# A change to a kernel

A Trainium2 kernel in raw Bass. Each change is traced through the code before it is run; then its result is given, and at the end why.

## The inputs

From the reference program:

~~~python
D_MODEL = 1024
BATCH = 1
SEQ = 256
DEPTH = 1
DEC_BATCH = 8
DEC_SEQ = 1
PAST_LEN = 1024
PAGE_SIZE = 128
CONV_WIDTH = D_MODEL // 4
CONV_K = 3
ATTN_HEAD_DIM = 64
ATTN_HEADS = (D_MODEL - CONV_WIDTH) // ATTN_HEAD_DIM
ATTN_WIDTH = ATTN_HEADS * ATTN_HEAD_DIM
D_MIX = CONV_WIDTH + ATTN_WIDTH
D_IN_PROJ = 3 * CONV_WIDTH + 3 * ATTN_WIDTH
DILATED_PATTERNS = ((128, 1), (512, 4), (2048, 16))
WINDOW_MAX = max(w for w, _ in DILATED_PATTERNS)
ATTN_SCALE = 1.0 / math.sqrt(ATTN_HEAD_DIM)
N_BUCKETS = 32
MAX_DISTANCE = WINDOW_MAX
MEM_TOKENS = 256
MEM_HEADS = 4
MEM_HEAD_DIM = D_MODEL // MEM_HEADS
MEM_WIDTH = MEM_HEADS * MEM_HEAD_DIM
MEM_SCALE = 1.0 / math.sqrt(MEM_HEAD_DIM)
N_EXPERTS = 32
TOP_K = 4
D_FF = D_MODEL
SWIGLU_LIMIT = 7.0
SWIGLU_ALPHA = 1.702
EXPERT_BLOCK = 128
LN_EPS = 1e-5
DEEPNORM_ALPHA = (2 * DEPTH) ** 0.25
DEEPNORM_BETA = (8 * DEPTH) ** -0.25
NEG_INF = -1e30
kernel_name = 'hymba_conv_dilated_attn_moe_decoder_step'
~~~

The reference program's inputs, by name, type and shape:

~~~text
x_prompt: float32 [1, 256, 1024]
x_sample: float32 [8, 1, 1024]
mem_prompt: float32 [1, 256, 1024]
cache_win_k: float32 [1, 8, 1024, 12, 64]
cache_win_v: float32 [1, 8, 1024, 12, 64]
state_conv: float32 [1, 8, 2, 256]
cache_mem_k: float32 [1, 8, 256, 4, 256]
cache_mem_v: float32 [1, 8, 256, 4, 256]
rel_bias_table: float32 [32, 12]
w_in: float32 [1, 1024, 3072]
w_conv: float32 [1, 3, 256]
w_out: float32 [1, 1024, 1024]
ln1_g: float32 [1, 1024]
ln1_b: float32 [1, 1024]
w_mem_q: float32 [1, 1024, 1024]
w_mem_k: float32 [1, 1024, 1024]
w_mem_v: float32 [1, 1024, 1024]
w_mem_o: float32 [1, 1024, 1024]
ln2_g: float32 [1, 1024]
ln2_b: float32 [1, 1024]
w_router: float32 [1, 1024, 32]
b_router: float32 [1, 32]
w_gate_up: float32 [1, 32, 1024, 2048]
b_gate_up: float32 [1, 32, 2048]
w_down: float32 [1, 32, 1024, 1024]
b_down: float32 [1, 32, 1024]
ln3_g: float32 [1, 1024]
ln3_b: float32 [1, 1024]
~~~

## The kernel

This version passes the check below. Parts that the changes do not touch are left out, as marked.

~~~python
import math
from contextlib import ExitStack
import numpy as np
import concourse.bass as bass
from concourse import mybir
F32 = mybir.dt.float32
BF16 = mybir.dt.bfloat16
F32R = mybir.dt.float32r
I32 = mybir.dt.int32
ALU = mybir.AluOpType
ACT = mybir.ActivationFunctionType
AX = mybir.AxisListType
P = 128
D = 1024
DC = D // P
NP_ = 256
NS = 8
T = NP_ + NS
TCH = [(0, P), (P, P), (2 * P, NS)]
CW = 256
H = 12
E = 64
AW = H * E
# ... lines 24 to 26 left out
MT = 256
NX = 32
# ... lines 29 to 35 left out
RING = 12
SHIFTS = 16
# ... lines 38 to 44 left out
GB0, GC0, HH0, Q0, K0, V0 = 0, 2, 4, 6, 12, 18
# ... lines 46 to 76 left out
        at[k] = (off, v.shape[1])
        off += v.shape[1]
    return np.concatenate(list(parts.values()), 1).astype(np.float32), at
# ... lines 80 to 86 stand in the diff
    s += [("wout", i) for i in range(4)] + [("wmq", i) for i in range(4)]
    for i in MEM_PAIRS:
        s += [("mqb", i), ("mk", 2 * i), ("mk", 2 * i + 1)]
    s += [("mv", b) for b in range(NS)] + [("wmo", i) for i in range(4)]
    return s
# ... lines 92 to 97 stand in the diff
ROUND = 4 * PER_EXPERT
def decoder_layer(nc, x_prompt, x_sample, mem_prompt, cache_win_k, cache_win_v, state_conv, cache_mem_k,
                  cache_mem_v, rel_bias_table, w_in, w_conv, w_out, ln1_g, ln1_b, w_mem_q, w_mem_k, w_mem_v,
                  w_mem_o, ln2_g, ln2_b, w_router, b_router, w_gate_up, b_gate_up, w_down, b_down, ln3_g,
                  ln3_b, const, y_prompt, y_sample, o_wk, o_wv, o_conv, o_mk, o_mv, o_sk, o_sv, o_sconv):
    ctx = ExitStack()
# ... lines 104 to 117 stand in the diff
        psf = ps[:, :, :].rearrange("p b n -> p (b n)")
        scratch_bias = nc.dram_tensor("scratch_bias", [H, SHIFTS, 384], F32, kind="Internal").ap()
        scratch_q = nc.dram_tensor("scratch_q", [NS, AW], F32, kind="Internal").ap()
        scratch_mq = nc.dram_tensor("scratch_mq", [NS, D], F32, kind="Internal").ap()
        scratch_self = nc.dram_tensor("scratch_self", [NS, H], F32, kind="Internal").ap()
        top = [0]
        def region(n):
            a = top[0]
            top[0] += n
            return a
        def view(a, *dims):
            n = int(np.prod(dims))
            v = arena[:, a:a + n] if a < ARENA else late[:, a - ARENA:a - ARENA + n]
            if len(dims) == 2:
                return v.rearrange("p (a b) -> p a b", a=dims[0])
            if len(dims) == 3:
                return v.rearrange("p (a b c) -> p a b c", a=dims[0], b=dims[1])
            return v
        a_const = region(NCONST)
        cst = view(a_const, NCONST)
        def con(name):
            a, n = CONST_AT[name]
            return cst[:, a:a + n]
        ident = con("ident")
# ... lines 142 to 150 left out
        xT = view(a_xT, DC, T)
        a_xh = region(3 * D)
        xh = view(a_xh, 3, D)
        a_bgu = region(2 * D)
        bgu3 = view(a_bgu, D).bitcast(BF16)
        xs3 = view(a_bgu + D, D // 2).bitcast(BF16)
        a_proj = region(24 * T)
        proj = view(a_proj, 24, T)
        mqT = view(a_proj + Q0 * T, DC, T)
        ks_nat = view(a_proj, AW)
        vs_nat = view(a_proj + AW, AW)
        knat = view(a_proj + V0 * T, 2, AW)
        a_mix = region(DC * T)
        mixT = view(a_mix, DC, T)
        a_memT = region(DC * MT)
        memT = view(a_memT, DC, MT)
        memkT = view(a_memT, DC, MT)
        memk_nat = view(a_xh, 2, D)
        qs_nat = view(a_xh + 2 * D, D)
        a_ss = region(200)
        ssc = view(a_ss, 200)
        assert top[0] <= ARENA, (top[0], ARENA)
# ... lines 173 to 195 stand in the diff
        par = tiny(6 + 4 * DC)
        wc = par[:, 0:6].rearrange("p (k c) -> p k c", k=3)
        gcol, bcol = ([par[:, 6 + DC * (2 * i + j):6 + DC * (2 * i + j) + DC] for i in range(2)] for j in range(2))
        par_rows = view(a_xh + D + 384, P)
# ... lines 200 to 204 left out
        tab = tiny(H)
        tab8 = tiny(NS * H)
# ... lines 207 to 211 left out
        dself = tiny(H)
# ... lines 213 to 237 left out
        lgt, gtm, eqm, cum, posm, gat, rex = (view(m2 + 96 * i, 3, NX) for i in (0, 1, 2, 3, 5, 6, 7))
        msk = view(m2 + 384, 48).bitcast(BF16).rearrange("p (t e) -> p t e", t=3)
        lgTs = view(m2 + 768, T)
        top8 = view(m2 + 768 + T, 3, 8)
# ... lines 242 to 249 stand in the diff
        s_ident = sem("s_ident")
        s_x0 = sem("s_x0")
        s_par = sem("s_par")
# ... lines 253 to 258 left out
        s_zero = sem("s_zero")
        s_xT = sem("s_xT")
        s_xT_out = sem("s_xT_out")
        s_mT = sem("s_mT")
        s_mT_out = sem("s_mT_out")
        s_xhi = sem("s_xhi")
        s_xlo = sem("s_xlo")
        s_whi = sem("s_whi")
        s_wlo = sem("s_wlo")
        s_wused = sem("s_wused")
        s_bgu = sem("s_bgu")
        s_bcut = sem("s_bcut")
        s_brest = sem("s_brest")
# ... lines 272 to 275 left out
        s_bt = sem("s_bt")
        s_bt_out = sem("s_bt_out")
        s_bscr = sem("s_bscr")
# ... lines 279 to 284 stand in the diff
        s_ka = sem("s_ka")
        s_mr = sem("s_mr")
# ... lines 287 to 293 stand in the diff
        s_ex = sem("s_ex")
        s_pn = sem("s_pn")
# ... lines 296 to 299 left out
        s_kq = sem("s_kq")
# ... lines 301 to 315 left out
        s_selfd = sem("s_selfd")
# ... lines 317 to 361 left out
        def loads(n):
            return {"wk": 3, "wv": 3, "qb": 0, "mqb": 0}.get(STREAM[n][0], 1)
        def landed_at(n):
            return 16 * sum(loads(m) for m in range(n % RING, n + 1, RING))
        LBASE = [16 * sum(loads(m) for m in range(s, NPRE, RING)) for s in range(RING)]
        def arrived(eng, key):
# ... lines 368 to 374 stand in the diff
            eng.wait_ge(landed[n % RING], landed_at(n))
        def slot(key):
            return ring[:, AT[key] % RING, :]
        def quarters(key):
            return slot(key).rearrange("p (k n) -> p k n", k=4)
        def halves(key):
            return slot(key).rearrange("p (k n) -> p k n", k=2)
        DENSE = ["win"] * 6 + ["wmv"] * 2 + ["wmk"] * 2 + ["wout"] * 2 + ["wmq"] * 2 + ["wmo"] * 2
        GROUP0 = {w: DENSE.index(w) for w in ("win", "wmv", "wmk", "wout", "wmq", "wmo")}
        TILE0 = {"win": 0, "wmv": 24, "wmk": 28, "wout": 32, "wmq": 40, "wmo": 48}
        def reader_done(eng, n):
            what, i = STREAM[n]
            if what == "xp":
                eng.wait_ge(s_xT, DC)
# ... lines 389 to 395 stand in the diff
                else:
                    per = 2 if what in ("wmv", "wmk") else 4
                    eng.wait_ge(s_dn, TILE0[what] + per * (i // 2 + 1))
            elif what == "qb":
                eng.wait_ge(s_kq, 2 * i + 2)
            elif what == "wk":
                eng.wait_ge(s_kr, i + 1)
            elif what == "mqb":
                by_dve, by_pool = ([o.index(b) for b in (2 * i, 2 * i + 1) if b in o] for o in (BY_DVE, BY_POOL))
                if by_dve:
                    eng.wait_ge(s_kr2, max(by_dve) + 1)
                if by_pool:
                    eng.wait_ge(s_kq, NS + max(by_pool) + 1)
            elif what == "mk":
                if i in BY_ACT:
                    eng.wait_ge(s_ka, BY_ACT.index(i) + 1)
                else:
                    summed = BY_DVE + tuple(b for b in BY_POOL if b not in BY_ACT)
                    eng.wait_ge(s_kr2, summed.index(i) + 1)
            else:
                eng.wait_ge(s_sav, i // 4 + 1 + (2 if what == "mv" else 0))
        def expert_slot(m):
            m %= ESLOTS
            return extra[m] if m < 4 else ring[:, (NPRE + m - 4) % RING, :]
        def expert_landed(m):
            m %= ESLOTS
            return landed_extra[m] if m < 4 else landed[(NPRE + m - 4) % RING]
# ... lines 423 to 428 stand in the diff
            if p % 4 == 3:
                eng.wait_ge(s_dn, p + 1)
            else:
                eng.wait_ge(s_wused, 3 * (p // 4) + p % 4 + 1)
        WPIECES = 2 * 12
# ... lines 434 to 439 left out
        def _(sp):
            sp.dma_start(ident, const[:, 0:P]).then_inc(s_ident, 16)
            for j in range(2):
# ... lines 443 to 445 left out
                if j == 0:
                    sp.dma_start(xh[0:NS, 2, :], x_sample.rearrange("b s d -> (b s) d")).then_inc(s_ident, 16)
            sp.dma_start(cst[:, P:NCONST], const[:, P:NCONST]).then_inc(s_const, 16)
            sp.dma_start(tab[0:NX, :], rel_bias_table).then_inc(s_const, 16)
            sp.dma_start(xh[0:2 * NS, 0, 0:CW], state_conv[0].rearrange("b k c -> (b k) c")).then_inc(s_const, 16)
            for n, (what, i) in enumerate(STREAM):
# ... lines 452 to 465 left out
                elif what in ("wk", "wv"):
# ... lines 467 to 471 left out
                    sp.dma_start(two[:, 1, 0:AW], c[896:PAST]).then_inc(done, 16)
# ... lines 473 to 475 left out
            def item_load(e0, m):
                e, i = e0 + m // PER_EXPERT, m % PER_EXPERT
                dst, done = expert_slot(m), expert_landed(m)
                if i < 8:
                    src = gate_rows[bass.ds(e, 1), i * P:(i + 1) * P, :].rearrange("a p n -> (a p) n")
                    sp.dma_start(dst, src).then_inc(done, 16)
                else:
                    src = down_rows[bass.ds(e, 1), (i - 8) * 2 * P:(i - 7) * 2 * P, :].rearrange(
                        "a (k p) n -> p (a k) n", p=P)
                    sp.dma_start(dst.rearrange("p (k n) -> p k n", k=2), src).then_inc(done, 16)
# ... lines 486 to 524 left out
            for t in (LORDER[1], LORDER[0], LORDER[2]):
# ... lines 526 to 529 left out
                if t < 2:
                    sp.dma_start(yp[:, t, :], yo[:, t, :]).then_inc(s_yst, 16)
                else:
                    sp.dma_start(y_sample.rearrange("b s d -> (b s) d"), yo[0:NS, 2, :]).then_inc(s_yst, 16)
# ... lines 534 to 538 left out
        def _(pool):
            nc.gpsimd.memset(tab[NX:NX + 1, :], 1.0).then_inc(s_zero, 1)
            pool.wait_ge(s_zero, 1)
            nc.gpsimd.memset(xs3, 0.0).then_inc(s_xz, 1)
            pool.wait_ge(s_xz, 1)
            pool.wait_ge(s_const, 48)
            nc.gpsimd.tensor_copy(tab8[0:NX + 1, :].rearrange("p (b h) -> p b h", b=NS),
                                  tab[0:NX + 1, :].unsqueeze(1).broadcast_to((NX + 1, NS, H))).then_inc(s_zero, 1)
            pool.dma_start(par_rows[0:6, :], w_conv[0].rearrange("k (c p) -> (k c) p", p=P)).then_inc(s_par, 16)
            for i, v in enumerate((ln1_g, ln1_b, ln2_g, ln2_b)):
                pool.dma_start(par_rows[6 + DC * i:6 + DC * i + DC, :], v[0].rearrange("(c p) -> c p", p=P)).then_inc(
                    s_par, 16)
            with nc.allow_non_contiguous_dma(reason="one router bias per row"):
                pool.dma_start(brc[0:NX, :], b_router[0].rearrange("(e a) -> e a", a=1)).then_inc(s_par, 16)
            for i in range(3):
                pool.dma_start(bgu_f[NX * i:NX * i + NX, :], b_gate_up[0]).then_inc(s_bgu, 16)
            pool.dma_start(o_sconv[0, :, 0, :], state_conv[0, :, 1, :]).then_inc(s_stored, 16)
# ... lines 556 to 561 stand in the diff
                dst = ring[:, n % RING, 0:2 * width].rearrange("p (b n) -> p b n", b=2)
                pool.dma_start(dst, src[2 * i:2 * i + 2].unsqueeze(0).broadcast_to((P, 2, width))).then_inc(
                    done, 16)
            def products(kq, kk, width, b):
                arrived(pool, (kq, b // 2))
                arrived(pool, (kk, b))
                q = slot((kq, b // 2))[:, (b % 2) * width:(b % 2 + 1) * width]
                k = halves((kk, b))[:, :, 0:width]
                nc.gpsimd.tensor_tensor(k, k, q.unsqueeze(1).broadcast_to((P, 2, width)), ALU.mult).then_inc(
                    s_kq, 1)
# ... lines 572 to 582 stand in the diff
            pool.dma_start(rows(o_wk), knat).then_inc(s_kvst, 16)
            pool.dma_start(flat(o_sk), ks_nat[0:NS, :]).then_inc(s_kvst, 16)
            pool.dma_start(flat(o_sv), vs_nat[0:NS, :]).then_inc(s_kvst, 16)
# ... lines 586 to 591 left out
            pool.wait_ge(s_selfd, 1)
            pool.dma_start(scratch_self, dself[0:NS, :]).then_inc(s_selfw, 16)
# ... lines 594 to 596 left out
                    s_selfw, 16)
            mrows = lambda o: o[0, 0].rearrange("m h e -> m (h e)").rearrange("(k p) n -> p k n", p=P)
# ... lines 599 to 605 stand in the diff
                spread("mqb", scratch_mq, D, i, s_mq[i])
            for b in BY_POOL:
                products("mqb", "mk", D, b)
# ... lines 609 to 611 left out
            pool.dma_start(g3[:, 0, :], ln3_g.broadcast_to((P, D))).then_inc(s_g3, 16)
            pool.dma_start(g3[:, 1, :], ln3_b.broadcast_to((P, D))).then_inc(s_g3, 16)
            pool.wait_ge(s_yz, 1)
            pool.dma_start(yb[0:NX], b_down[0].rearrange("e (h n) -> e h n", h=2)).then_inc(s_first, 16)
            for t in range(2):
                pool.wait_ge(s_x2b, t + 1)
                nc.gpsimd.tensor_tensor(x3[:, t, 2, :], rest[:, t, :], x3[:, t, 1, :], ALU.subtract).then_inc(s_x3, 1)
# ... lines 619 to 621 left out
            nc.gpsimd.tensor_tensor(y1, y1, g3[:, 0, :], ALU.mult).then_inc(s_y1, 1)
            pool.wait_ge(s_y1, 1)
            nc.gpsimd.tensor_tensor(y1, y1, g3[:, 1, :], ALU.add).then_inc(s_y1, 1)
        @block.scalar
# ... lines 626 to 636 stand in the diff
            def high_part(p):
                if p >= WPIECES:
                    return
                if p % 2 == 0:
                    arrived(act, ("win", p // 2))
                if p >= 2:
                    piece_used(act, p - 2)
                nc.scalar.copy(w_hi[p % 2], win_piece(p)).then_inc(s_whi, 1)
            high_part(0)
            for g in range(6):
                for p in range(4 * g, 4 * g + 4):
                    high_part(p + 1)
# ... lines 649 to 664 stand in the diff
                parts = ((0, 256), (256, 512)) if wide_ else ((0, 128), (128, 384))
                for c, (a, z) in enumerate(parts):
                    src = ps[:, 4 + b, a:z] if wide_ else lg[:, b, a:z]
                    nc.scalar.activation(lg[:, b, a:z], src, ACT.Exp, bias=nm[:, b, c:c + 1],
                                         accum_out=sm[:, b, c:c + 1]).then_inc(s_ex, 1)
            def pt_out(h, n):
# ... lines 671 to 673 left out
                nc.scalar.copy(pt[:, h % 2, 0:n], ps[:, 6, 0:n]).then_inc(s_pt_out, 1)
            def av_out(h):
                act.wait_ge(s_av, h + 1)
                r = E * (h % 2)
                nc.scalar.copy(mixT[r:r + E, 2 + h // 2, 0:NP_], ps[r:r + E, 7, 0:NP_]).then_inc(s_av_out, 1)
            for step in range(H + 2):
# ... lines 680 to 686 left out
                if f is not None and f % 2 == 1:
                    g = f // 2
                    for m in range(2):
                        n = 24 + 2 * g + m
                        dst = (memv if g < 2 else memk_nat)[:, m, 512 * (g % 2):512 * (g % 2) + 512]
                        dense_out(n, dst, 512)
            def sample_exp(k, n, own_score):
# ... lines 694 to 696 left out
                if own_score:
                    nc.scalar.activation(es[0:n, 256:257], ssm[0:n, 0:1], ACT.Exp,
                                         bias=ssm[0:n, 2:3]).then_inc(s_sex, 1)
            def sample_av_out(k, width):
                for g in range(2):
                    act.wait_ge(s_sav, 2 * k + g + 1)
                    nc.scalar.copy(avs[:, g, 0:width], psf[:, 2048 + 1024 * g:2048 + 1024 * g + width]).then_inc(
                        s_sav_out, 1)
            def layer_norm(k):
                for t, (_, n) in enumerate(TCH):
# ... lines 707 to 709 left out
                    nc.scalar.activation(xh[0:n, t, :], psf[0:n, 512 * ROWB[t]:512 * ROWB[t] + D], ACT.Identity,
                                         bias=mv[0:n, t, 1:2], scale=rstd[0:n, t, 1:2]).then_inc(s_xh, 1)
# ... lines 712 to 757 left out
            for t, (_, n) in enumerate(TCH):
# ... lines 759 to 762 left out
                nc.scalar.copy(x3[:, t, 0, :] if t < 2 else xs3[0:n, :], psf[0:n, 512 * b:512 * b + D]).then_inc(
# ... lines 764 to 775 left out
            nc.scalar.copy(xTe, ps[:, 6:8, :].rearrange("p b (c n) -> p (b c) n", n=P)).then_inc(e_gx_out, 1)
            def pair(it, last=False):
                for a in range(2):
                    act.wait_ge(e_g2, 2 * it + (a + 1))
                    nc.scalar.activation(sg_, g2, ACT.Sigmoid, scale=1.702).then_inc(e_sig, 1)
                    if a == 1 and not last:
                        act.wait_ge(e_gx, it + 2)
                        nc.scalar.copy(xTe, ps[:, 6:8, :].rearrange("p b (c n) -> p (b c) n", n=P)).then_inc(
                            e_gx_out, 1)
                    act.wait_ge(e_at, 2 * it + (a + 2))
                    nc.scalar.copy(actT, ps[:, 2, :].rearrange("p (q n) -> p q n", q=4)).then_inc(e_at_out, 1)
                act.wait_ge(e_dn, 2 * it + 2)
                if last:
                    nc.scalar.copy(yb[:, 0, :], ps[:, 4, :]).then_inc(e_yb, 1)
                else:
                    nc.scalar.copy(yb, ps[:, 4:6, :]).then_inc(e_yb, 1)
# ... lines 792 to 796 left out
        def _(dve):
            own = [0]
            def link(ins):
                own[0] += 1
                ins.then_inc(dve_own, 1)
                dve.wait_ge(dve_own, own[0])
            dve.wait_ge(s_const, 48)
            def low_parts(p0, p1):
                for p in range(p0, p1):
# ... lines 806 to 825 stand in the diff
            nc.vector.tensor_copy(bself[0:NS * H, :], ps[0:NS * H, 5, 32:33]).then_inc(s_bt_out, 1)
# ... lines 827 to 856 stand in the diff
                    link(nc.vector.scalar_tensor_tensor(o, u[:, c, 0:NP_ - back], wc[:, tap, c:c + 1], o,
                                                        ALU.mult, ALU.add))
# ... lines 859 to 890 stand in the diff
                nc.vector.tensor_scalar(nm[:, b, :], mx[:, b, :], -1.0, None, ALU.mult).then_inc(s_nm, 1)
            def head_norm(h, parts):
                b = h % 2
                dve.wait_ge(s_ex, 2 * h + 2)
                link(nc.vector.reciprocal(rs[:, b, :], sm[:, b, :]))
                for c, (a, z) in enumerate(parts):
                    ins = nc.vector.tensor_scalar(lg[:, b, a:z], lg[:, b, a:z], rs[:, b, c:c + 1], None, ALU.mult)
                    ins.then_inc(s_pn, 1)
            def key_sums(kk, width, heads, b, n_products, done):
                dve.wait_ge(s_kq, n_products)
                n = width // heads
# ... lines 902 to 907 stand in the diff
                for c in range(2):
                    for h in range(MH):
                        k = halves(("mk", b))[:, c, MT * h:MT * h + MT]
                        q = slot(("mqb", b // 2))[:, (b % 2) * D + MT * h:(b % 2) * D + MT * h + MT]
                        to = (c * NS + b) * MH + h
                        ins = nc.vector.tensor_tensor_reduce(k, k, q, 1.0, 0.0, ALU.mult, ALU.add,
                                                             ssc[:, to:to + 1])
                ins.then_inc(s_kr2, 1)
# ... lines 916 to 922 stand in the diff
            for c in range(DC):
                dve.wait_ge(s_mkT, c + 1)
                nc.vector.tensor_copy(memkT[:, c, :], ps[:, 4 + c % 4, 0:MT]).then_inc(s_mkT_out, 1)
            def sample_softmax(k, heads):
# ... lines 927 to 935 left out
                nc.vector.tensor_scalar(ssm[0:n, 2:3], ssm[0:n, 1:2], -1.0, None, ALU.mult).then_inc(s_snm, 1)
# ... lines 937 to 941 left out
                nc.vector.tensor_scalar(es[0:n, 0:w], es[0:n, 0:w], ssm[0:n, 4:5], None, ALU.mult).then_inc(s_spn, 1)
# ... lines 943 to 946 left out
                if k == 0:
                    nc.vector.tensor_tensor(selfw[0:NS, 0:n], ps[0:NS, 6, 0:n], con("own")[0:NS, :],
                                            ALU.mult).then_inc(s_spT_out, 1)
                nc.vector.tensor_copy(pts[:, :, 0:n], ps[:, 5, 0:2 * n].rearrange("p (c n) -> p c n", c=2)).then_inc(
                    s_spT_out, 1)
            def sample_pick(k):
                for g in range(2):
# ... lines 954 to 956 left out
                    for c in range(HP if k == 0 else DC):
# ... lines 958 to 963 left out
                        else:
                            nc.vector.tensor_copy(mixT[:, c, c0:c0 + 4], lanes[:, c // 2, :]).then_inc(s_sat_out, 1)
            def residual(n0):
                for n in range(n0, n0 + DC):
                    dve.wait_ge(s_dn, n + 1)
                    x = xT[:, n - n0, :]
                    nc.vector.scalar_tensor_tensor(x, x, ALPHA, ps[:, n % 4, 0:T], ALU.mult, ALU.add).then_inc(
# ... lines 971 to 1132 left out
            nc.vector.tensor_tensor(gat, rex, wide(rsum.unsqueeze(2)), ALU.mult).then_inc(s_rt_out, 1)
# ... lines 1134 to 1136 left out
            nc.vector.tensor_scalar(xT, xT, ALPHA, None, ALU.mult).then_inc(s_alpha, 1)
            dve.wait_ge(s_rt, 4)
            for half in range(2):
                nc.vector.tensor_copy(SelT[0:NX, half, :], ps[0:NX, 3, 0:T]).then_inc(s_rt_out, 1)
# ... lines 1141 to 1145 left out
            def swiglu(k):
                dve.wait_ge(e_u2, k + 2)
                nc.vector.scalar_tensor_tensor(u2, u2, 1.0, g2, ALU.add, ALU.mult).then_inc(e_mul, 1)
# ... lines 1149 to 1151 left out
                nc.vector.tensor_tensor(act_, u2, sg_, ALU.mult).then_inc(e_act, 1)
            def add_scattered(n):
                dve.wait_ge(e_y_out, DC * n + 1)
                for c in range(DC):
                    dve.wait_ge(e_y, DC * n + (c + 1))
                    nc.vector.tensor_tensor(xT[:, c, :], xT[:, c, :], ps[:, 2 + c % 2, 0:T], ALU.add).then_inc(
# ... lines 1158 to 1162 left out
            with dve.Fori(0, pairs) as it:
# ... lines 1164 to 1167 left out
                nc.vector.tensor_copy(SelT[:, 0, :], ps[:, 3, 0:T]).then_inc(e_st_out, 1)
                nc.vector.tensor_copy(SelT[0:64, 1, :], ps[64:P, 3, 0:T]).then_inc(e_st_out, 1)
                nc.vector.tensor_copy(SelT[64:P, 1, :], ps[0:64, 3, 0:T]).then_inc(e_st_out, 1)
# ... lines 1171 to 1182 left out
        def _(pe):
            mm = nc.tensor.matmul
            tp = nc.tensor.transpose
            pe.wait_ge(s_ident, 32)
            x2 = halves(("xp", 0))
# ... lines 1188 to 1220 stand in the diff
            def dense_half(what, i, tiles):
                arrived(pe, (what, i))
# ... lines 1223 to 1225 left out
                for j in range(count):
# ... lines 1227 to 1230 left out
                    for k in range(4):
                        kk = 4 * (i % 2) + k
# ... lines 1233 to 1237 left out
            def columns(x):
                return [(lambda n: ps[:, n % 4, 0:T],
                         lambda w, k, kk, j=j: w[:, k, P * j:P * j + P],
                         lambda w, k, kk: x[:, kk, :]) for j in range(4)]
            def token_rows(x):
                return [(lambda n: ps[:, n % 4, :],
                         lambda w, k, kk, m=m: x[:, kk, P * m:P * m + P],
                         lambda w, k, kk: w[:, k, :]) for m in range(2)]
            def win_half(i):
                for p in (2 * i, 2 * i + 1):
                    pe.wait_ge(s_wlo, p + 1)
                    for j in range(4):
                        n = 4 * (i // 2) + j
                        if p % 4 == 0 and n >= 4:
                            pe.wait_ge(s_dn_out, n - 3)
# ... lines 1253 to 1261 stand in the diff
                    if p % 4 < 3:
                        ins.then_inc(s_wused, 1)
# ... lines 1264 to 1273 stand in the diff
            for i in range(6, 12):
# ... lines 1275 to 1281 stand in the diff
            for k, (src, t) in enumerate([(V0, 0), (V0, 1), (V0, 2), (K0, 0), (K0, 1), (K0, 2)]):
                turn(k + 1, proj[:, src:src + HP, :], TCH[t][0], TCH[t][1], HP)
            def scores(h):
# ... lines 1285 to 1290 left out
                mm(ps[:, b, P:3 * P], q[:, P:2 * P], k[:, 0:2 * P], start=True, stop=True).then_inc(s_sc, 1)
# ... lines 1292 to 1298 left out
            def values(h):
# ... lines 1300 to 1303 left out
                v = vnat[:, :, E * h:E * h + E]
                mm(ps[r:r + E, 7, 0:P], v[:, 0, :], pt[:, h % 2, 0:P], start=True, stop=True)
# ... lines 1306 to 1312 stand in the diff
                if 1 <= step <= H:
                    probs_turned(step - 1)
                if step >= 2:
                    values(step - 2)
                f = FILL.get(step)
# ... lines 1318 to 1328 left out
            def sample_attention(k, heads, vv, width):
# ... lines 1330 to 1350 left out
                for g in range(2):
                    terms = [0, 1, 2] if k == 0 else [0, 1]
# ... lines 1353 to 1404 left out
            turn(7, mqT, NP_, NS, DC)
            for h in range(H, H + MH + 2):
                j = h - H
                if j < MH:
# ... lines 1409 to 1415 stand in the diff
                                     memkT[:, 2 * j + ec, :], start=(ec == 0), stop=(ec == 1))
                    ins.then_inc(s_sc, 1)
# ... lines 1418 to 1616 left out
~~~

## The check

Each version is built for the chip and then run in the instruction-level simulator with its race detector on. The run must end, and the outputs must be finite and agree with the reference within bounds. A version can fail by a data race, a semaphore race, a deadlock, NaN or inf, wrong values, a read of memory that it has not written, or a refusal by the build. The simulator fills memory that was never written with NaN and refuses most reads of bytes that still belong to an earlier tile.

## Change 1, to the kernel above

~~~diff
--- before.py
+++ after.py
@@ -80,7 +80,7 @@
 CONST, CONST_AT = constants()
 NCONST = CONST.shape[1]
 def stream():
-    s = [("xp", 0), ("mp", 0)] + [("win", i) for i in range(12)]
+    s = [("xp", 0)] + [("win", i) for i in range(4)] + [("mp", 0)] + [("win", i) for i in range(4, 12)]
     for i in range(4):
         s += [("qb", i), ("wk", 2 * i), ("wk", 2 * i + 1), ("wmv", i)]
     s += [("wmk", i) for i in range(4)] + [("wv", b) for b in range(NS)]
@@ -92,6 +92,7 @@
 STREAM = stream()
 AT = {key: n for n, key in enumerate(STREAM)}
 NPRE = len(STREAM)
+NATB = (4, 4, 6, 0, 2, 4, 6, 4)
 FILL = {1: 0, 2: 1, 4: 2, 5: 3, 7: 4, 8: 5, 10: 6, 11: 7}
 PER_EXPERT = 12
 ESLOTS = 16
@@ -104,14 +105,17 @@
     with ctx:
         def sem(name):
             return ctx.enter_context(nc.semaphore(name))
+        with ExitStack() as split:
+            ring_split = split.enter_context(nc.sbuf_tensor("ring_split", [P, RING, 2048], F32R))
         ring = ctx.enter_context(nc.sbuf_tensor("ring", [P, RING, 2048], F32))
-        LATE = 2 * AW + H * 256 + 2 * D + 2 * 512 + 2 * 512
+        EARLY = 2 * DC * T + 2 * 1024
+        SPLIT_HEADS = 3
+        LATE = EARLY + (H - SPLIT_HEADS) * 256 + 128
         ARENA = 28590 - LATE
         arena = ctx.enter_context(nc.sbuf_tensor("arena", [P, ARENA], F32))
         with ExitStack() as early:
             x_split = early.enter_context(nc.sbuf_tensor("x_split", [P, 2, DC, T], F32R))
-            w_split = early.enter_context(nc.sbuf_tensor("w_split", [P, 2, 2, 1024], F32R))
-        assert 2 * DC * T + 4 * 1024 <= LATE
+            w_split = early.enter_context(nc.sbuf_tensor("w_split", [P, 2, 1024], F32R))
         late = ctx.enter_context(nc.sbuf_tensor("late", [P, LATE], F32))
         nswi = ctx.enter_context(nc.sbuf_tensor("nswi", [1, 4], I32))
         ps = ctx.enter_context(nc.psum_tensor("ps", [P, 8, 512], F32))
@@ -173,23 +177,25 @@
         top[0] = ARENA
         a_vnat = region(2 * AW)
         vnat = view(a_vnat, 2, AW)
-        a_bias = region(H * 256)
-        bias = view(a_bias, H, 256)
         a_memv = region(2 * D)
         memv = view(a_memv, 2, D)
         a_lg = region(2 * 512)
         lg = view(a_lg, 2, 512)
         a_pt = region(2 * 512)
         pt = view(a_pt, 2, 512)
-        assert top[0] == ARENA + LATE
+        a_tail = region(3 * D)
+        assert top[0] == ARENA + LATE and a_tail <= ARENA + EARLY
+        bias_parts = (view(a_mix + 4 * T, SPLIT_HEADS, 256), view(ARENA + EARLY, H - SPLIT_HEADS, 256))
+        def bias_of(h):
+            return bias_parts[0][:, h, :] if h < SPLIT_HEADS else bias_parts[1][:, h - SPLIT_HEADS, :]
         x_hi, x_lo = ([x_split[:, i, c, :] for c in range(DC)] for i in range(2))
-        w_hi, w_lo = ([w_split[:, b, i, :] for b in range(2)] for i in range(2))
-        bgu_f = view(a_mix, 2 * D)
+        w_hi = [w_split[:, b, :] for b in range(2)]
+        bgu_f = view(a_proj + K0 * T, 2 * D)
         b_row = view(a_xh + D, 384)
-        es = view(a_bias, 264)
-        pts = view(a_bias + 264, 2, 128)
-        selfw = view(a_bias + 264 + 256, 128)
-        avs = view(a_bias + 264 + 384, 2, D)
+        es = view(a_tail, 264)
+        pts = view(a_tail + 264, 2, 128)
+        selfw = view(a_tail + 264 + 256, 128)
+        avs = view(a_tail + 264 + 384, 2, D)
         stT = tiny(2 * 16).rearrange("p (c n) -> p c n", c=2)
         us = tiny(2 * NS).rearrange("p (c b) -> p c b", c=2)
         ul = tiny(2 * 2).rearrange("p (c k) -> p c k", c=2)
@@ -242,8 +248,8 @@
         left, rsum = (view(m2 + 792 + T + 3 * i, 3) for i in range(2))
         cmax, over, lim4 = view(m2 + 798 + T, 1), view(m2 + 799 + T, 1), view(m2 + 800 + T, 4)
         assert 804 + T <= 2 * AW
-        extra = [view(a, 2048) for a in (a_memT, a_memv, a_lg, a_bias + D)]
-        yo = view(a_bias, 3, D)
+        extra = [view(a, 2048) for a in (a_memT, a_memv, a_lg, a_tail + D)]
+        yo = view(a_tail, 3, D)
         landed = [sem(f"landed{s}") for s in range(RING)]
         landed_extra = [sem(f"landed_extra{i}") for i in range(4)]
         s_const = sem("s_const")
@@ -279,6 +285,7 @@
         s_bias = sem("s_bias")
         s_nat = sem("s_nat")
         s_nat_out = sem("s_nat_out")
+        s_nat_act = sem("s_nat_act")
         s_qscr = sem("s_qscr")
         s_mq = [sem(f"s_mq{i}") for i in range(4)]
         s_kr2 = sem("s_kr2")
@@ -287,7 +294,7 @@
         s_alpha = sem("s_alpha")
         s_first = sem("s_first")
         s_yz = sem("s_yz")
-        s_spread = sem("s_spread")
+        s_spread = [sem(f"s_spread{i}") for i in range(4)]
         s_conv = sem("s_conv")
         s_sc = sem("s_sc")
         s_nm = sem("s_nm")
@@ -368,7 +375,7 @@
             n = AT[key]
             if key[0] in ("qb", "mqb"):
                 if key[0] == "qb":
-                    eng.wait_ge(s_spread, 16 * (key[1] + 1))
+                    eng.wait_ge(s_spread[key[1]], 16)
                 else:
                     eng.wait_ge(s_mq[key[1]], 16)
                 return
@@ -389,7 +396,7 @@
             elif what == "mp":
                 eng.wait_ge(s_mT, DC)
             elif what == "win":
-                eng.wait_ge(s_wlo, 2 * i + 2)
+                piece_used(eng, 2 * i + 1)
             elif what in GROUP0:
                 if i % 2 == 0:
                     eng.wait_ge(s_half, GROUP0[what] + i // 2 + 1 - GROUP0["wmv"])
@@ -423,6 +430,8 @@
         def item_arrived(eng, r, m):
             base = 0 if m % ESLOTS < 4 else LBASE[(NPRE + m % ESLOTS - 4) % RING]
             eng.wait_ge(expert_landed(m), 48 * r + (16 * (m // ESLOTS) + 16 + base))
+        def w_lo(p):
+            return ring_split[:, AT[("win", p // 2)] % RING, 1024 * (p % 2):1024 * (p % 2) + 1024]
         def win_piece(p):
             return slot(("win", p // 2))[:, 1024 * (p % 2):1024 * (p % 2) + 1024]
         def piece_used(eng, p):
@@ -556,6 +565,12 @@
             pool.wait_ge(s_bt_out, 1)
             pool.dma_start(scratch_bias, b_row[0:H, :].unsqueeze(1).broadcast_to((H, SHIFTS, 384))).then_inc(
                 s_bscr, 16)
+            pool.wait_ge(s_bscr, 16)
+            for j in range(P // SHIFTS):
+                for i, (h0, h1) in enumerate(((0, SPLIT_HEADS), (SPLIT_HEADS, H))):
+                    diagonals = bass.AP(scratch_bias.tensor, P - 1 - SHIFTS * j + SHIFTS * 384 * h0,
+                                        [[383, SHIFTS], [SHIFTS * 384, h1 - h0], [1, 256]])
+                    pool.dma_start(bias_parts[i][SHIFTS * j:SHIFTS * j + SHIFTS], diagonals).then_inc(s_bias, 16)
             def spread(kind, src, width, i, done):
                 n = AT[(kind, i)]
                 reader_done(pool, n - RING)
@@ -572,11 +587,10 @@
             pool.wait_ge(s_nat_out, 1)
             pool.dma_start(scratch_q, qs_nat[0:NS, 0:AW]).then_inc(s_qscr, 16)
             pool.wait_ge(s_qscr, 16)
-            for b in range(NS):
-                if b % 2 == 0:
-                    spread("qb", scratch_q, AW, b // 2, s_spread)
-                products("qb", "wk", AW, b)
-            pool.wait_ge(s_nat_out, 7)
+            for i in range(NS // 2):
+                spread("qb", scratch_q, AW, i, s_spread[i])
+            pool.wait_ge(s_nat_out, 4)
+            pool.wait_ge(s_nat_act, 3)
             rows = lambda o: o[0, 0].rearrange("s h e -> s (h e)").rearrange("(k p) n -> p k n", p=P)
             flat = lambda o: o[0, :, 0].rearrange("b h e -> b (h e)")
             pool.dma_start(rows(o_wv), vnat).then_inc(s_kvst, 16)
@@ -599,7 +613,7 @@
             pool.wait_ge(s_dn_out, 32)
             pool.dma_start(mrows(o_mv), memv).then_inc(s_mst, 16)
             pool.dma_start(mrows(o_mk), memk_nat).then_inc(s_mst, 16)
-            pool.wait_ge(s_nat_out, 8)
+            pool.wait_ge(s_nat_out, 5)
             pool.dma_start(scratch_mq, qs_nat[0:NS, :]).then_inc(s_qscr, 16)
             pool.wait_ge(s_qscr, 32)
             for i in MEM_PAIRS:
@@ -626,11 +640,7 @@
         def _(act):
             for c in range(DC):
                 act.wait_ge(s_xT, c + 1)
-                nc.scalar.copy(xT[:, c, :], ps[:, c % 4, 0:T]).then_inc(s_xT_out, 1)
-                act.wait_ge(s_xT_out, c + 1)
-                nc.scalar.copy(x_hi[c], xT[:, c, :]).then_inc(s_xhi, 1)
-            act.wait_ge(s_bgu, 48)
-            nc.scalar.copy(bgu3[0:2 * NX, :], bgu_f[0:2 * NX, :]).then_inc(s_bcut, 1)
+                nc.scalar.copy(x_hi[c], ps[:, c, 0:T]).then_inc(s_xhi, 1)
             def dense_out(n, dst, width, scale=1.0):
                 act.wait_ge(s_dn, n + 1)
                 nc.scalar.activation(dst, ps[:, n % 4, 0:width], ACT.Copy, scale=scale).then_inc(s_dn_out, 1)
@@ -649,16 +659,17 @@
                 for n in range(4 * g, 4 * g + 4):
                     dense_out(n, proj[:, n, :], T, 0.125 if Q0 <= n < K0 else 1.0)
                 if g == 0:
+                    act.wait_ge(s_bgu, 48)
+                    nc.scalar.copy(bgu3[0:2 * NX, :], bgu_f[0:2 * NX, :]).then_inc(s_bcut, 1)
+                if g == 1:
                     act.wait_ge(s_brest, 1)
                     nc.scalar.copy(bgu3[0:NX, :], bgu_f[0:NX, :]).then_inc(s_bcut, 1)
-                if g == 1:
+                if g == 2:
                     act.wait_ge(s_brest, 2)
                     nc.scalar.copy(bgu3[0:3 * NX, :], bgu_f[0:3 * NX, :]).then_inc(s_bgu3, 1)
-            act.wait_ge(s_bscr, 16)
-            for j in range(P // SHIFTS):
-                diagonals = bass.AP(scratch_bias.tensor, P - 1 - SHIFTS * j,
-                                    [[383, SHIFTS], [SHIFTS * 384, H], [1, 256]])
-                act.dma_start(bias[SHIFTS * j:SHIFTS * j + SHIFTS], diagonals).then_inc(s_bias, 16)
+            for k, dst, n in ((2, vnat[:, 1, :], P), (4, knat[:, 0, :], P), (6, ks_nat[0:NS, :], NS)):
+                act.wait_ge(s_nat, k + 1)
+                nc.scalar.copy(dst, psf[0:n, 512 * NATB[k]:512 * NATB[k] + AW]).then_inc(s_nat_act, 1)
             def expo(h, wide_):
                 act.wait_ge(s_nm, h + 1)
                 b = h % 2
@@ -806,20 +817,13 @@
                     if p % 2 == 0:
                         arrived(dve, ("win", p // 2))
                     dve.wait_ge(s_whi, p + 1)
-                    if p >= 2:
-                        piece_used(dve, p - 2)
-                    nc.vector.tensor_tensor(w_lo[p % 2], win_piece(p), w_hi[p % 2].bitcast(F32),
+                    nc.vector.tensor_tensor(w_lo(p), win_piece(p), w_hi[p % 2].bitcast(F32),
                                             ALU.subtract).then_inc(s_wlo, 1)
             for c in range(DC):
                 dve.wait_ge(s_xhi, c + 1)
-                nc.vector.tensor_tensor(x_lo[c], xT[:, c, :], x_hi[c].bitcast(F32), ALU.subtract).then_inc(s_xlo, 1)
-            for c in range(DC):
-                dve.wait_ge(s_mT, c + 1)
-                nc.vector.tensor_copy(memT[:, c, :], ps[:, 4 + c % 4, 0:MT]).then_inc(s_mT_out, 1)
-            dve.wait_ge(s_bcut, 1)
-            nc.vector.tensor_tensor(bgu_f[0:2 * NX, :], bgu_f[0:2 * NX, :], bgu3[0:2 * NX, :],
-                                    ALU.subtract).then_inc(s_brest, 1)
-            low_parts(0, 2)
+                nc.vector.tensor_copy(xT[:, c, :], ps[:, c, 0:T]).then_inc(s_xT_out, 1)
+                nc.vector.tensor_tensor(x_lo[c], ps[:, c, 0:T], x_hi[c].bitcast(F32), ALU.subtract).then_inc(s_xlo, 1)
+            low_parts(0, 4)
             dve.wait_ge(s_bt, 1)
             nc.vector.tensor_copy(b_row[0:H, :], ps[0:H, 4, 0:384]).then_inc(s_bt_out, 1)
             nc.vector.tensor_copy(bsm, ps[:, 5, 0:2 * H].rearrange("p (c h) -> p c h", c=2)).then_inc(s_bt_out, 1)
@@ -827,30 +831,38 @@
             nc.vector.tensor_copy(stT, ps[:, 6, 0:32].rearrange("p (c n) -> p c n", c=2)).then_inc(s_bt_out, 1)
             nc.vector.tensor_copy(par, ps[:, 6, 32:32 + 6 + 4 * DC]).then_inc(s_bt_out, 1)
             def rows_out(k, dst, n, width):
-                b = (4, 4, 6, 4, 6, 4, 6)[k] if k < 7 else 4
+                b = NATB[k]
                 dve.wait_ge(s_nat, k + 1)
                 nc.vector.tensor_copy(dst, psf[0:n, 512 * b:512 * b + width]).then_inc(s_nat_out, 1)
-            low_parts(2, 6)
+            low_parts(4, 6)
+            dve.wait_ge(s_bcut, 1)
+            nc.vector.tensor_tensor(bgu_f[0:2 * NX, :], bgu_f[0:2 * NX, :], bgu3[0:2 * NX, :],
+                                    ALU.subtract).then_inc(s_brest, 1)
+            low_parts(6, 9)
+            for c in range(DC):
+                dve.wait_ge(s_mT, c + 1)
+                nc.vector.tensor_copy(memT[:, c, :], ps[:, 4 + c % 4, 0:MT]).then_inc(s_mT_out, 1)
+                if c == 3:
+                    low_parts(9, 10)
+            low_parts(10, 11)
             dve.wait_ge(s_bcut, 2)
-            nc.vector.tensor_tensor(bgu_f[0:NX, :], bgu_f[0:NX, :], bgu3[0:NX, :],
-                                    ALU.subtract).then_inc(s_brest, 1)
+            nc.vector.tensor_tensor(bgu_f[0:NX, :], bgu_f[0:NX, :], bgu3[0:NX, :], ALU.subtract).then_inc(s_brest, 1)
+            low_parts(11, 12)
             link(nc.vector.tensor_tensor(one3[0:3 * NX, :], ident[0:3 * NX, 0:NX], ident[0:3 * NX, NX:2 * NX],
                                          ALU.add))
             link(nc.vector.tensor_tensor(one3[0:3 * NX, :], one3[0:3 * NX, :], ident[0:3 * NX, 2 * NX:3 * NX],
                                          ALU.add))
-            low_parts(6, 16)
-            rows_out(0, qs_nat[0:NS, 0:AW], NS, AW)
-            low_parts(16, 18)
             dve.wait_ge(s_dn_out, 6)
             dve.wait_ge(s_par, 16 * 6)
             dve.wait_ge(s_bt_out, 5)
             u = proj[:, GC0:GC0 + 2, :]
             link(nc.vector.tensor_tensor(u, u, proj[:, HH0:HH0 + 2, :], ALU.mult))
+            low_parts(12, 13)
             nc.vector.tensor_copy(us, u[:, :, NP_:T]).then_inc(s_conv, 1)
             nc.vector.tensor_copy(ul, u[:, :, NP_ - 2:NP_]).then_inc(s_conv, 1)
-            link(nc.vector.tensor_scalar(mixT[:, 0, :], u[:, 0, :], wc[:, 2, 0:1], None, ALU.mult))
-            low_parts(18, 19)
-            link(nc.vector.tensor_scalar(mixT[:, 1, :], u[:, 1, :], wc[:, 2, 1:2], None, ALU.mult))
+            for c in range(2):
+                link(nc.vector.tensor_scalar(mixT[:, c, :], u[:, c, :], wc[:, 2, c:c + 1], None, ALU.mult))
+                low_parts(13 + c, 14 + c)
             for tap, back in ((1, 1), (0, 2)):
                 for c in range(2):
                     o = mixT[:, c, back:NP_]
@@ -859,32 +871,33 @@
                     o = mixT[:, c, NP_:T]
                     st = stT[:, c, :].rearrange("p (b k) -> p k b", k=2)[:, tap, :]
                     link(nc.vector.scalar_tensor_tensor(o, st, wc[:, tap, c:c + 1], o, ALU.mult, ALU.add))
-                low_parts(20 - tap, 21 - tap)
+                    p = 15 + 2 * (1 - tap) + c
+                    low_parts(p, p + 1)
+            rows_out(0, qs_nat[0:NS, 0:AW], NS, AW)
+            low_parts(19, 20)
             link(nc.vector.tensor_tensor(mixT[:, 0:2, :], mixT[:, 0:2, :], proj[:, GB0:GB0 + 2, :], ALU.mult))
-            low_parts(21, WPIECES)
+            low_parts(20, WPIECES)
+            rows_out(1, vnat[:, 0, :], P, AW)
+            rows_out(3, vs_nat[0:NS, :], NS, AW)
+            rows_out(5, knat[:, 1, :], P, AW)
             nc.vector.tensor_copy(beforeb, con("before")).then_inc(s_low, 1)
             nc.vector.tensor_copy(onesb, con("ones")).then_inc(s_low, 1)
-            rows_out(1, vnat[:, 0, :], P, AW)
-            rows_out(2, vnat[:, 1, :], P, AW)
-            rows_out(3, vs_nat[0:NS, :], NS, AW)
-            rows_out(4, knat[:, 0, :], P, AW)
-            rows_out(5, knat[:, 1, :], P, AW)
-            rows_out(6, ks_nat[0:NS, :], NS, AW)
-            dve.wait_ge(s_nat_out, 7)
-            dve.wait_ge(s_qscr, 16)
-            q_s = qs_nat[0:NS, 0:AW]
-            link(nc.vector.tensor_tensor(q_s, q_s, ks_nat[0:NS, :], ALU.mult))
-            nc.vector.tensor_reduce(dself[0:NS, :], q_s.rearrange("p (h e) -> p h e", h=H), AX.X, ALU.add).then_inc(
-                s_selfd, 1)
+            def own_scores():
+                dve.wait_ge(s_nat_act, 3)
+                dve.wait_ge(s_qscr, 16)
+                q_s = qs_nat[0:NS, 0:AW]
+                link(nc.vector.tensor_tensor(q_s, q_s, ks_nat[0:NS, :], ALU.mult))
+                nc.vector.tensor_reduce(dself[0:NS, :], q_s.rearrange("p (h e) -> p h e", h=H), AX.X,
+                                        ALU.add).then_inc(s_selfd, 1)
             def head_max(h):
                 b = h % 2
                 dve.wait_ge(s_sc, h + 1)
                 if h == 0:
-                    dve.wait_ge(s_bias, 16 * (P // SHIFTS))
+                    dve.wait_ge(s_bias, 32 * (P // SHIFTS))
                 if h >= 2:
                     dve.wait_ge(s_pt, h - 1)
                 for c, (a, z, w) in enumerate(((0, 128, 128), (128, 384, 0))):
-                    nc.vector.tensor_tensor_reduce(lg[:, b, a:z], ps[:, 4 + b, a:z], bias[:, h, w:256], 1.0, -3e38,
+                    nc.vector.tensor_tensor_reduce(lg[:, b, a:z], ps[:, 4 + b, a:z], bias_of(h)[:, w:256], 1.0, -3e38,
                                                    ALU.add, ALU.max, mx[:, b, c:c + 1]).then_inc(dve_own, 1)
                     own[0] += 1
                 dve.wait_ge(dve_own, own[0])
@@ -902,6 +915,12 @@
                 src = halves((kk, b))[:, :, 0:width].rearrange("p c (h e) -> p c h e", e=n)
                 dst = ssc[:, 0:2 * NS * heads].rearrange("p (c b h) -> p c b h", c=2, b=NS)[:, :, b, :]
                 nc.vector.tensor_reduce(dst, src, AX.X, ALU.add).then_inc(done, 1)
+            def key_products(b):
+                arrived(dve, ("qb", b // 2))
+                arrived(dve, ("wk", b))
+                q = slot(("qb", b // 2))[:, (b % 2) * AW:(b % 2 + 1) * AW]
+                k = halves(("wk", b))[:, :, 0:AW]
+                nc.vector.tensor_tensor(k, k, q.unsqueeze(1).broadcast_to((P, 2, AW)), ALU.mult).then_inc(s_kq, 1)
             def key_scores(b):
                 arrived(dve, ("mqb", b // 2))
                 arrived(dve, ("mk", b))
@@ -916,7 +935,10 @@
             for step in range(H + 1):
                 if step < H:
                     head_max(step)
+                if step == 1:
+                    own_scores()
                 if 2 <= step < 2 + NS:
+                    key_products(step - 2)
                     key_sums("wk", AW, H, step - 2, step - 1, s_kr)
                 if step < H:
                     head_norm(step, ((0, 128), (128, 384)))
@@ -1188,33 +1210,33 @@
             for c in range(DC):
                 if c % 4 == 0:
                     pe.wait_ge(landed[0] if c else s_x0, 16)
-                if c >= 4:
-                    pe.wait_ge(s_xT_out, c - 3)
                 cols = slice(P * c, P * c + P)
-                tp(ps[:, c % 4, 0:P], x2[:, 0, cols], ident)
-                tp(ps[:, c % 4, P:2 * P], x2[:, 1, cols], ident)
-                tp(ps[:, c % 4, NP_:T], xh[0:NS, 2, cols], ident[0:NS, 0:NS]).then_inc(s_xT, 1)
-            arrived(pe, ("mp", 0))
-            m2_ = halves(("mp", 0))
-            for c in range(DC):
-                if c >= 4:
-                    pe.wait_ge(s_mT_out, c - 3)
-                tp(ps[:, 4 + c % 4, 0:P], m2_[:, 0, P * c:P * c + P], ident)
-                tp(ps[:, 4 + c % 4, P:2 * P], m2_[:, 1, P * c:P * c + P], ident).then_inc(s_mT, 1)
-            pe.wait_ge(s_mT_out, DC)
-            pe.wait_ge(s_const, 48)
-            pe.wait_ge(s_zero, 2)
-            oh = con("oh")[0:NX + 1, :]
-            tb = tab[0:NX + 1, :]
-            mm(ps[0:H, 4, 0:384], tb, oh[:, 0:384], start=True, stop=True)
-            for c in range(2):
-                mm(ps[:, 5, c * H:(c + 1) * H], oh[:, 384 + c * P:384 + (c + 1) * P], tb, start=True, stop=True)
-            mm(ps[0:NS * H, 5, 32:33], tab8[0:NX + 1, :], oh[:, 640:641], start=True, stop=True)
-            for c in range(2):
-                tp(ps[:, 6, 16 * c:16 * c + 16], xh[0:2 * NS, 0, P * c:P * c + P], ident[0:2 * NS, 0:2 * NS])
-            pe.wait_ge(s_par, 16 * 6)
-            n_par = 6 + 4 * DC
-            tp(ps[:, 6, 32:32 + n_par], par_rows[0:n_par, :], ident[0:n_par, 0:n_par]).then_inc(s_bt, 1)
+                tp(ps[:, c, 0:P], x2[:, 0, cols], ident)
+                tp(ps[:, c, P:2 * P], x2[:, 1, cols], ident)
+                tp(ps[:, c, NP_:T], xh[0:NS, 2, cols], ident[0:NS, 0:NS]).then_inc(s_xT, 1)
+            def turn_memory():
+                arrived(pe, ("mp", 0))
+                pe.wait_ge(s_bt_out, 5)
+                m2_ = halves(("mp", 0))
+                for c in range(DC):
+                    if c >= 4:
+                        pe.wait_ge(s_mT_out, c - 3)
+                    tp(ps[:, 4 + c % 4, 0:P], m2_[:, 0, P * c:P * c + P], ident)
+                    tp(ps[:, 4 + c % 4, P:2 * P], m2_[:, 1, P * c:P * c + P], ident).then_inc(s_mT, 1)
+            def small_turns():
+                pe.wait_ge(s_const, 48)
+                pe.wait_ge(s_zero, 2)
+                oh = con("oh")[0:NX + 1, :]
+                tb = tab[0:NX + 1, :]
+                mm(ps[0:H, 4, 0:384], tb, oh[:, 0:384], start=True, stop=True)
+                for c in range(2):
+                    mm(ps[:, 5, c * H:(c + 1) * H], oh[:, 384 + c * P:384 + (c + 1) * P], tb, start=True, stop=True)
+                mm(ps[0:NS * H, 5, 32:33], tab8[0:NX + 1, :], oh[:, 640:641], start=True, stop=True)
+                for c in range(2):
+                    tp(ps[:, 6, 16 * c:16 * c + 16], xh[0:2 * NS, 0, P * c:P * c + P], ident[0:2 * NS, 0:2 * NS])
+                pe.wait_ge(s_par, 16 * 6)
+                n_par = 6 + 4 * DC
+                tp(ps[:, 6, 32:32 + n_par], par_rows[0:n_par, :], ident[0:n_par, 0:n_par]).then_inc(s_bt, 1)
             def stay_awake(n, out):
                 for _ in range(n):
                     mm(out, ident, ident, start=True, stop=True)
@@ -1253,9 +1275,9 @@
                         for k in range(2):
                             kk = 2 * (p % 4) + k
                             cols = slice(512 * k + P * j, 512 * k + P * j + P)
-                            terms = ((w_hi, x_hi), (w_hi, x_lo), (w_lo, x_hi))
+                            terms = ((w_hi[p % 2], x_hi), (w_hi[p % 2], x_lo), (w_lo(p), x_hi))
                             for m, (w, x) in enumerate(terms):
-                                ins = mm(ps[:, n % 4, 0:T], w[p % 2][:, cols], x[kk],
+                                ins = mm(ps[:, n % 4, 0:T], w[:, cols], x[kk],
                                          start=(kk == 0 and m == 0), stop=(kk == 7 and m == 2))
                         if p % 4 == 3:
                             ins.then_inc(s_dn, 1)
@@ -1264,10 +1286,16 @@
             pe.wait_ge(s_xlo, DC)
             for i in range(6):
                 win_half(i)
+                if i == 1:
+                    small_turns()
+                if i == 3:
+                    turn_memory()
             def turn(k, src, col, n, chunks):
-                b = (4, 4, 6, 4, 6, 4, 6)[k] if k < 7 else 4
-                if k in (3, 4, 5, 6):
-                    pe.wait_ge(s_nat_out, k - 1)
+                b = NATB[k]
+                if k == 5:
+                    pe.wait_ge(s_nat_out, 2)
+                if k == 6:
+                    pe.wait_ge(s_nat_act, 1)
                 for c in range(chunks):
                     ins = tp(psf[0:n, 512 * b + P * c:512 * b + P * c + P], src[:, c, col:col + n], ident)
                 ins.then_inc(s_nat, 1)
@@ -1275,7 +1303,7 @@
                 win_half(i)
                 if i == 6:
                     pe.wait_ge(s_dn_out, 12)
-                    pe.wait_ge(s_bt_out, 5)
+                    pe.wait_ge(s_mT_out, DC)
                     turn(0, proj[:, Q0:K0, :], NP_, NS, HP)
             pe.wait_ge(s_dn_out, 24)
             pe.wait_ge(s_nat_out, 1)
@@ -1306,7 +1334,8 @@
                 mm(ps[r:r + E, 7, P:NP_], v[:, 0, :], pt[:, h % 2, P:NP_], start=True, stop=False)
                 mm(ps[r:r + E, 7, P:NP_], v[:, 1, :], pt[:, h % 2, NP_:NP_ + P], start=False,
                    stop=True).then_inc(s_av, 1)
-            pe.wait_ge(s_nat_out, 7)
+            pe.wait_ge(s_nat_out, 4)
+            pe.wait_ge(s_nat_act, 3)
             for step in range(H + 2):
                 if step < H:
                     scores(step)
@@ -1409,7 +1438,7 @@
                     if j >= 2:
                         pe.wait_ge(s_ex, 2 * h - 2)
                     if j == 0:
-                        pe.wait_ge(s_nat_out, 8)
+                        pe.wait_ge(s_nat_out, 5)
                     for qc in range(2):
                         for ec in range(2):
                             ins = mm(ps[:, 4 + h % 2, MT * qc:MT * qc + MT], mqT[:, 2 * j + ec, P * qc:P * qc + P],
~~~

### Trace

1. The diff, in order.
- `stream()`: `mp` moves behind four `win` items.
- `NATB`: a PSUM bank table for the row turns.
- Allocation: `ring_split` aliases `ring`; `w_split` loses its low half; `LATE` is rewritten.
- Late views: `bias` splits in two, `bgu_f` moves into `proj`, and `es`, `pts`, `selfw`, `avs`, `extra[3]`, `yo` move to `a_tail`.
- Semaphores: `s_nat_act` is new and `s_spread` becomes four.
- `reader_done` for `win` follows PE; `w_lo(p)` lies in the ring.
- Pool: it issues the bias DMAs and spreads all `qb`, with no `wk` products.
- ACT: it writes only `x_hi`; the `bgu` cuts shift a group; it evacuates turns 2, 4, 6.
- DVE: it copies `xT`, reorders low parts, gains `own_scores` and `key_products`.
- PE: x turns use eight banks; `small_turns` and `turn_memory` come later; waits change.

2. Space. T=264. EARLY = 2·8·264 + 2048 = 6272. LATE = 6272 + 9·256 + 128 = 8704. The old LATE was 1536+3072+2048+2048 = 8704, so `ARENA` is unchanged. The late regions are 1536+2048+1024+1024+3072 = 8704, and `a_tail` is at 5632 ≤ 6272. Both asserts hold. `ring_split` has the size of `ring` and is released before it, the same aliasing idiom as `x_split` under `late`.

3. Ring order. xp=0, win0..3=1..4, mp=5, win4..11=6..13, and qb0 stays at 14. Slot 1 goes win0 → win11 and slot 5 goes mp → wmv0. Does `win` release early? `piece_used(eng, 2*i+1)`: for i=0, p=1 waits `s_wused` 2; for i=1, p=3 waits `s_dn` 4; for i=11, p=23 waits `s_dn` 24. Each is the last PE read of that slot, which now covers the low half. Closed.

4. In-place low part. DVE reads `win_piece(p)` and writes the same bytes as F32R after `s_whi` p+1, so ACT has read the piece. PE waits `s_wlo` p+1. `w_hi[p % 2]` is rewritten after `piece_used(p-2)`, and PE could use p-2 only after DVE's low part p-2. The removed DVE wait guarded the old low buffer only.

5. x turns. PE fills bank c for c=0..7, ACT reads bank c, and DVE reads it after `s_xhi` c+1. No bank has two engines at once. The first matmul into bank 0 follows `s_xlo` 8, and `small_turns` writes banks 4 to 6 later on that same queue. The Trainium skill's PSUM page makes any two engines on one bank and quadrant an error; this wait separates them.

6. Could the reordered interleave deadlock? DVE runs low 0..3, which needs ACT `high_part(3)`, hence PE piece 1. PE finishes pieces 0..3 and issues `small_turns`; DVE takes `s_bt`. `high_part(4)` precedes `dense_out(0..3)`. Low 5 needs `high_part(5)`, hence `s_dn` 4. `s_bcut` 1 comes from ACT at g=0, just before that. Low 6..8 need PE pieces 4..6, whose `s_dn_out` waits are 1..4. `turn_memory` waits `s_bt_out` 5, already met; at c=4 it needs `s_mT_out` 1. DVE after c=3 does low 9, needing `high_part(9)`, hence `s_dn` 8 and `s_brest` 1: both exist. Low 10 needs piece 8, after PE leaves `turn_memory`, for which DVE has copied all it needs. `s_bcut` 2 comes at g=1, `s_brest` 2 precedes ACT's g=2 wait. The convolution calls then cover 12, 13, 14, 15, 16, 17, 18, next 19, then 20..23: every piece once. Turn 0 waits `s_dn_out` 12 and `s_mT_out` 8; PE's own `s_nat_out` wait for its copy comes after win_half(11). No cycle.

7. `bgu_f` at `a_proj + K0*T` covers proj tiles 12 to 19. Does `dense_out(12)` overwrite it while it is needed? The last reader is ACT's own copy at g=2, after `s_brest` 2, and tile 12 is written at g=3 after `s_dn` 13, which needs `s_wlo` 16 and so `s_whi` 16, from a `high_part` that ACT issues after that copy. Closed.

8. Turn banks. Turns 1 to 6 use bank pairs 4, 6, 0, 2, 4, 6. Banks 0 to 3 are free by `s_dn_out` 24. Turn 5 waits `s_nat_out` 2 (rows 0, 1), turn 6 waits `s_nat_act` 1 (row 2). Attention waits `s_nat_out` 4 and `s_nat_act` 3, all seven. Row 7 then makes 5, matching the changed waits in Pool and PE.

9. Overlays of turn outputs now on ACT. `knat` half 0 lies over V tiles; `s_nat` 5 puts all V turns before it. `ks_nat` lies over GB/GC tiles, which DVE's convolution reads. ACT waits `s_nat` 7; turn 6 follows turn 5, which waits for row 1, issued by DVE after the final convolution multiply and its `link` wait. Ordered through three engines.

10. Bias. Pool waits `s_bscr` 16, then 8·2 DMAs give 256, equal to `32 * (P // SHIFTS)`. The offset 127−16j+6144·h0 with step 383 has minimum 0 (j=7, row 15 counted as 15+112 under 127 shift) and stays in its head rows. Correction: row s is at 384s + (127−16j−s), whose column is 0 at j=7, s=15; in range. Part 1 at late 6272 lies beyond the early tensors. Part 0 lies on `mixT` chunks 4 to 6; convolution writes chunks 0 and 1, and chunk 4 is first written by `av_out(4)`, downstream of `head_max(4)`, after heads 0 to 2 were read.

11. ACT lost its `s_bscr` wait, while `memk_nat` covers `b_row`. `expo(0)` needs `s_nm`, which DVE posts after `s_bias`, itself after `s_bscr`; the write is later still. Closed.

12. Pool stalls on qb3 (n=26, reader qb0): `s_kq` 2, from DVE `key_products` 0 and 1 at steps 2 and 3. These need qb0, wk0, wk1: Pool has already issued qb0 and SP loads wk independently. `own_scores` at step 1 needs `s_qscr` 16, already done. wmk0 (n=30) reuses qb1, `s_kq` 4 at step 5, while its FILL is at step 7. wk7 needs `s_kr` 2 at step 3, and wmv3 behind it is wanted at step 5. Progress holds. `s_kq` gets Pool increments later only after `s_nat_out` 5, whose DVE copy is for turn 7, past the attention heads on PE; the copy's own line is left out.

13. Tail views. `selfw` (6152 to 6280) and `avs` (6280 to 8328) overlap bias part 1; sample softmax on DVE comes after the head loop and feeds the `avs` chain. `es` covers only old `w_hi` bytes, long read.

14. No fault was found. The riskiest new access is the in-place low part in the ring, closed by `dve.wait_ge(s_whi, p + 1)` and `piece_used(eng, 2 * i + 1)`. Residual risk sits in left-out lines. The forecast is a pass.

Verdict before the run: it passes the check (chance of passing: 82 in 100).

### Result

The version passed the check. It also gave the right result on a Trainium2 chip.

## Why change 1 passed

A near version failed with a data race:

~~~text
PsumBankConflict: PSUM bank conflict (core 0): DVE READ(ps) and the earlier Activation READ(ps) both use PSUM bank 0, partitions 0-31, and nothing orders them: the earlier instruction is Activation instruction #1 and engine DVE is only synchronized with Activation instructions through #0.
Prior Instruction I-1267 : ACT TensorCopy wait:S[s_xT]>=1 out=[dt.float32r@x_split_set:[[4224, 128], [1, 264]]] in=[dt.float32@ps_set:[[4096, 128], [1, 264]]]  update:S[s_xhi]++1
Current Instruction I-1721 : DVE TensorCopy wait:S[s_xT]>=1 out=[dt.float32@arena_set+1953:[[19886, 128], [1, 264]]] in=[dt.float32@ps_set:[[4096, 128], [1, 264]]]  update:S[s_xT_out]++1
~~~

From that version to this one:

~~~diff
--- before.py
+++ after.py
@@ -295,5 +295,5 @@
         s_first = sem("s_first")
         s_yz = sem("s_yz")
-        s_spread = sem("s_spread")
+        s_spread = [sem(f"s_spread{i}") for i in range(4)]
         s_conv = sem("s_conv")
         s_sc = sem("s_sc")
@@ -376,5 +376,5 @@
             if key[0] in ("qb", "mqb"):
                 if key[0] == "qb":
-                    eng.wait_ge(s_spread, 16 * (key[1] + 1))
+                    eng.wait_ge(s_spread[key[1]], 16)
                 else:
                     eng.wait_ge(s_mq[key[1]], 16)
@@ -589,5 +589,5 @@
             pool.wait_ge(s_qscr, 16)
             for i in range(NS // 2):
-                spread("qb", scratch_q, AW, i, s_spread)
+                spread("qb", scratch_q, AW, i, s_spread[i])
             pool.wait_ge(s_nat_out, 4)
             pool.wait_ge(s_nat_act, 3)
@@ -821,7 +821,6 @@
                                             ALU.subtract).then_inc(s_wlo, 1)
             for c in range(DC):
-                dve.wait_ge(s_xT, c + 1)
+                dve.wait_ge(s_xhi, c + 1)
                 nc.vector.tensor_copy(xT[:, c, :], ps[:, c, 0:T]).then_inc(s_xT_out, 1)
-                dve.wait_ge(s_xhi, c + 1)
                 nc.vector.tensor_tensor(x_lo[c], ps[:, c, 0:T], x_hi[c].bitcast(F32), ALU.subtract).then_inc(s_xlo, 1)
             low_parts(0, 4)
~~~

The easiest place to break is the x turn. ACT now copies `x_hi[c]` straight from `ps[:, c, 0:T]`, and DVE reads the same bank for `xT` and for `x_lo[c]`. Bank c is ready for both on the same `s_xT` increment.

In this version DVE waits `dve.wait_ge(s_xhi, c + 1)` before the `xT` copy. That increment sits on ACT's copy, so ACT has finished with bank c before DVE reads it.

The near version waited only `s_xT` there and put the `s_xhi` wait after the copy. Its message names exactly that pair: ACT instruction #1 reading bank 0 with `update:S[s_xhi]++1`, and the DVE TensorCopy with `wait:S[s_xT]>=1`. The rule is in the message and in the Trainium skill's PSUM page: two engines on one bank and quadrant at once collide, reads against reads included. Eight banks, one per c, keep PE's later x turns away from both readers.

The near diff also splits `s_spread` into four. No message shows what the shared semaphore would have done. The first three `qb` spreads can be in flight together (the fourth waits `s_kq` 2), and the DMA page says a shared count can pass before the earlier DMA has fully landed; a semaphore race there is likely, not shown.

The trace in hindsight. Step 5 decided it: it put DVE's reads of each bank after `s_xhi` and cited the bank rule; the near version had that wait only after its first read.

Step 10 is loose in "The offset … has minimum 0": the start offset itself is at least 15, and it is the column of row s, 127−16j−s, that reaches 0. The step corrects itself: row s starts at 384s + (127−16j−s).

Step 12 passes over the split of `s_spread` without saying why it is made. Steps 12 and 14 lean on left-out lines, as they say. The result settles the doubts about progress and the tail overlays for the simulator; the chip run gave the right result too.

To carry over. When a second engine is moved to read a PSUM bank directly, check that its wait is on the first reader's completion and not only on the writer's, since two reads of one bank and quadrant also collide.
